# A change to a kernel

A Trainium2 kernel in Tile. Each change is traced through the code before it is run; then its result is given, and at the end why.

## The inputs

From the reference program:

~~~python
D_MODEL = 2048
BATCH = 1
SEQ = 256
DEPTH = 1
GLA_HEADS = 4
GLA_DK = D_MODEL // 8
GLA_DV = D_MODEL // 4
GLA_KEY = GLA_HEADS * GLA_DK
GLA_VAL = GLA_HEADS * GLA_DV
GLA_GATE_RANK = 16
GLA_TAU = 16.0
GLA_CHUNK = 64
HY_WIDTH = D_MODEL
HY_ORDER = 2
HY_SHORT = 3
HY_EMB = 33
HY_FILTER_HIDDEN = 64
HY_FAST_DECAY = 0.3
HY_SLOW_DECAY = 1.5
HY_DECAY_TARGET = 1e-2
HY_FILTER_OUT = HY_ORDER * 2 * HY_WIDTH
N_BRANCH = 2
D_FF = 4 * D_MODEL
LN_EPS = 1e-5
DEEPNORM_ALPHA = (2 * DEPTH) ** 0.25
DEEPNORM_BETA = (8 * DEPTH) ** -0.25
IN_SPLIT_SIZES = (GLA_KEY, GLA_KEY, GLA_VAL, GLA_VAL, GLA_GATE_RANK, GLA_GATE_RANK, 3 * HY_WIDTH, N_BRANCH * D_MODEL)
IN_WIDTH = sum(IN_SPLIT_SIZES)
kernel_name = 'hybrid_gla_hyena_deepnorm_block'
~~~

The reference program's inputs, by name, type and shape:

~~~text
x: float32 [1, 256, 2048]
w_in: float32 [1, 2048, 16416]
gla_wa2_f: float32 [1, 16, 1024]
gla_ba_f: float32 [1, 1024]
gla_wa2_b: float32 [1, 16, 1024]
gla_ba_b: float32 [1, 1024]
gla_norm_g: float32 [1, 2048]
w_gla_o: float32 [1, 2048, 2048]
hy_conv_w: float32 [1, 3, 6144]
hy_conv_b: float32 [1, 6144]
hy_w1: float32 [1, 33, 64]
hy_b1: float32 [1, 64]
hy_w2: float32 [1, 64, 64]
hy_b2: float32 [1, 64]
hy_w3: float32 [1, 64, 64]
hy_b3: float32 [1, 64]
hy_w4: float32 [1, 64, 8192]
hy_b4: float32 [1, 8192]
hy_freq: float32 [1, 64]
hy_skip: float32 [1, 2, 2048]
w_hy_o: float32 [1, 2048, 2048]
w_out: float32 [1, 2048, 2048]
ln1_g: float32 [1, 2048]
ln1_b: float32 [1, 2048]
w_ff1: float32 [1, 2048, 8192]
w_ff2: float32 [1, 8192, 2048]
ln2_g: float32 [1, 2048]
ln2_b: float32 [1, 2048]
~~~

## The kernel

This version passes the check below. Parts that the changes do not touch are left out, as marked.

~~~python
import math
from collections import deque
from contextlib import ExitStack, nullcontext
import concourse.bass as bass
import concourse.tile as tile
from concourse import mybir
from concourse._compat import with_exitstack
F32 = mybir.dt.float32
F32R = mybir.dt.float32r
I32 = mybir.dt.int32
AF = mybir.ActivationFunctionType
ALU = mybir.AluOpType
DRAM = bass.MemoryType.DRAM
P = 128
D = 2048
L = 256
NT = L // P
KT = D // P
HEADS = 4
D_FF = 4 * D
LN_EPS = 1e-5
ALPHA = 2.0 ** 0.25
# ... lines 23 to 28 stand in the diff
FF_PAIRS = W_OUT_END + LEAD
SLOTS = D_FF // P - LEAD
RUNS = ((0, 4, 1, 0), (4, 13, 0, 0), (13, 23, 1, 4), (23, 33, 0, 9), (33, 43, 1, 14), (43, 52, 0, 19), (52, SLOTS, 1, 24))
FORMED = dict(zip((5, 6, 8, 9, 10, 14, 15, 17, 19, 20, 24, 25, 27, 29, 30, 34, 35, 37, 39, 40, 44, 45, 47, 49, 50, 53, 54,
                   SLOTS + 1), range(LEAD // 2, D_FF // P // 2)))
OPENING = 5
PIECES = tuple((k, 1) for k in range(6)) + tuple((k, 2) for k in range(6, KT, 2))
TWO_PI = 2.0 * math.pi
RED_C1 = 6.28125
RED_C2 = float.fromhex("0x1.fb4p-10")
RED_C3 = TWO_PI - RED_C1 - RED_C2
MAGIC = 1.5 * 2.0 ** 23
PI_LO = 3.1415925
@with_exitstack
def block_kernel(
    ctx: ExitStack,
    tc: tile.TileContext,
    x: bass.AP,
    first: bass.AP,
    wblk: bass.AP,
    wa2: bass.AP,
# ... lines 50 to 67 left out
):
    nc = tc.nc
    MM = nc.tensor.matmul
    base = ctx.enter_context(tc.tile_pool(name="base", bufs=1))
    wp = ctx.enter_context(tc.tile_pool(name="wp", bufs=2))
    mmp = ctx.enter_context(tc.tile_pool(name="mmp", bufs=4, space=bass.MemoryType.PSUM))
    sdp = ctx.enter_context(tc.tile_pool(name="sdp", bufs=4, space=bass.MemoryType.PSUM))
    drp = ctx.enter_context(tc.tile_pool(name="drp", bufs=1, space=DRAM))
    def psum_main(name):
        return mmp.tile([P, 512], F32, tag="mm", name=name)
    def psum_side(name):
        return sdp.tile([P, 512], F32, tag="sd", name=name)
    def split_hi_lo(hi, lo, src):
        return (nc.scalar.copy(hi, src),
                nc.vector.tensor_tensor(lo, src, hi.bitcast(F32), op=ALU.subtract))
    nblk = wblk.shape[0]
    queue = deque()
    fetched = [0]
    stop_at, last_low = [W_OUT_END - 3], [None]
    def fetch():
        n = fetched[0]
        if n >= stop_at[0]:
            return
        fetched[0] = n + 1
        raw = wp.tile([P, D], F32, tag="raw", bufs=3, name=f"raw{n}")
        nc.sync.dma_start(raw, wblk[n])
        parts = []
        for h in range(2):
# ... lines 96 to 102 stand in the diff
    side = []
    clock = [0, 0]
    def later(d, fn):
        clock[1] += 1
        side.append((clock[0] + d, clock[1], fn))
    def pump():
        clock[0] += 1
        due = sorted((e for e in side if e[0] <= clock[0]), key=lambda e: e[:2])
        for e in due:
            side.remove(e)
        for e in due:
            e[2]()
    def drain():
        for e in sorted(side, key=lambda e: e[:2]):
            e[2]()
        side.clear()
    def next_block():
        fetch()
        return queue.popleft()
    FULL = slice(0, L)
    def channel_psum(name):
        return psum_main(name).rearrange("p (a b) -> p a b", a=2)
    def channel_products(ps, act, half, kts, ts=FULL, opens=True):
        hi, lo = half
        at = [(kt, slice(kt % 8 * P, (kt % 8 + 1) * P)) for kt in kts]
# ... lines 128 to 130 left out
        def low():
            for kt, js in at:
                MM(ps[:, 0, ts], lo[:, js], act[:, kt, 0, ts], start=False, stop=False)
        for part in (high, low) if kts[0] == 0 else (low, high):
# ... lines 135 to 139 left out
    def channel_sum(dst, ps, name, scale=1.0):
        low = base.tile([P, L], F32, tag="low", name=name)
        with tc.high_priority():
            nc.scalar.activation(low, ps[:, 1], AF.Copy, scale=scale)
            nc.vector.scalar_tensor_tensor(in_order(dst), by_parity(ps[:, 0]), scale, by_parity(low),
                                           op0=ALU.mult, op1=ALU.add)
    def channel_pair(act, name, dst, scale=1.0):
        for c in range(2):
            ps = channel_psum(f"{name}_{c}")
# ... lines 149 to 151 left out
            channel_sum(dst[:, c], ps, f"{name}_l{c}", scale)
# ... lines 153 to 160 left out
    def finish_block(ps, act, parts, n):
        for h in range(n):
            high_by_tokens(ps, act, parts[h], range(8 * h, 8 * h + 8), slice(P, L))
# ... lines 164 to 167 left out
    def token_half(pss, act, half, tbs, kt0, ends=(0, KT - 1), order=lambda ins: ins):
# ... lines 169 to 179 left out
    def token_products(pss, act, blocks, tbs, b0):
        for b, parts in enumerate(blocks):
            for h in range(2):
                token_half(pss, act, parts[h], tbs, (b0 + b) * 4 + h * 2)
    def token_group(act, name):
        pss = [psum_main(f"{name}_{tb}") for tb in range(NT)]
# ... lines 186 to 191 left out
    def rsqrt_eps(dst, src, scale, pool, name):
# ... lines 193 to 195 left out
        nc.scalar.activation(t, src, AF.Ln, scale=scale, bias=eps_sb)
        root = nc.scalar.activation(y, t, AF.Exp, scale=-0.5)
        nc.vector.tensor_scalar(v, src, scale, LN_EPS, op0=ALU.mult, op1=ALU.add)
        nc.vector.scalar_tensor_tensor(t, y, v, y, op0=ALU.mult, op1=ALU.mult)
        nc.vector.tensor_scalar(t, t, -0.5, 1.5, op0=ALU.mult, op1=ALU.add)
        nc.vector.tensor_tensor(dst, y, t, op=ALU.mult)
# ... lines 202 to 209 left out
    dfth = base.tile([P, 8, P], F32R, tag="dfth", name="dfth")
    dftl = base.tile([P, 8, P], F32R, tag="dftl", name="dftl")
    as_sb = base.tile([P, L], F32R, tag="as", name="as_sb")
    a_low = base.tile([P, L], F32, tag="low", name="a_low")
    a_sum = base.tile([P, 2, L], F32, tag="sum", name="a_sum")
# ... lines 215 to 221 left out
    open_ps += [psum_side(f"open{b}").rearrange("p (a b) -> p a b", a=2) for b in range(3, OPENING)]
    with tc.tile_pool(name="xp", bufs=1) as xp, tc.tile_pool(name="xq", bufs=1) as xq:
# ... lines 224 to 231 left out
                raw = wp.tile([P, D], F32, tag="raw", bufs=3, name=f"xw{k0}")
# ... lines 233 to 235 left out
        pw = psum_side("warm")
        for _ in range(2):
# ... lines 238 to 261 left out
        for k0, n in PIECES:
            raw = pieces[k0]
            kts = range(k0, k0 + n)
            split_hi_lo(xT[:, k0:k0 + n, 0], xT[:, k0:k0 + n, 1], raw[:, :, 0:L])
            w = raw[:, :, L:].rearrange("p k (b j) -> p k b j", b=OPENING)
            def split(hi, lo, w, first=0):
                nc.scalar.copy(hi, w)
                if first == 0:
                    low = hi[:, :, 0, 96:]
                    nc.vector.tensor_tensor(low, w[:, :, 0, 96:], low.bitcast(F32), op=ALU.subtract)
                bs = slice(1 - first, None)
                nc.vector.tensor_tensor(lo[:, :, bs], w[:, :, bs], hi[:, :, bs].bitcast(F32), op=ALU.subtract)
            if k0 == 0:
                hi, lo = places[0]
                for bs in (slice(0, 3), slice(3, OPENING)):
                    split(hi[:, :, bs], lo[:, :, bs], w[:, :, bs], bs.start and 1)
            elif k0 == 14:
                for i in range(n):
                    split(places[k0 + i][0], places[k0 + i][1], w[:, i:i + 1])
            else:
                split(places[k0][0], places[k0][1], w)
# ... lines 283 to 292 left out
    def mm3(ps, lh, ll, rh, rl, start, stop, hold=False):
        ins = MM(ps, lh, rl, start=start, stop=False)
        if hold:
            tc.keep_in_program_order(ins)
        MM(ps, lh, rh, start=False, stop=False)
        MM(ps, ll, rh, start=False, stop=stop)
    T_dram = {}
# ... lines 300 to 302 left out
    def filt_consts():
        raw = fp.tile([P, 8, P], F32, tag="w4", bufs=2, name="dftraw")
        nc.gpsimd.dma_start(raw, dft_in)
        split_hi_lo(dfth, dftl, raw)
        raw = fp.tile([P, 4, P], F32, tag="w4", bufs=2, name="eoraw")
        nc.gpsimd.dma_start(raw, eo_in)
        eoh, eol = (fp.tile([P, 4, P], F32R, tag=t, name=t) for t in ("eoh", "eol"))
        split_hi_lo(eoh, eol, raw)
# ... lines 311 to 314 left out
        nc.scalar.copy(ws, mw)
        nc.vector.tensor_tensor(ws[64:], mw[64:], ws[64:].bitcast(F32), op=ALU.subtract)
# ... lines 317 to 326 left out
    def filt_layer(l):
        def run():
            mw, mc, g = fst["mw"], fst["mc"], fst["g"]
            with tc.high_priority():
                gx = fp.tile([P, 512], F32R, tag="wb", name=f"gx{l}")
                gh, gl = gx[:, 0:L], gx[0:64, L:]
                nc.scalar.copy(gh, g)
                nc.vector.tensor_tensor(gl, g[0:64], gh[0:64].bitcast(F32), op=ALU.subtract)
                pm = psum_side(f"mlp{l}")
                MM(pm[:, 0:L], mw[:, l], gh, start=True, stop=False)
                MM(pm[:, 0:L], mw[0:64, l], gl, start=False, stop=True)
                a = fp.tile([P, L], F32, tag="sr", name=f"mlpa{l}")
                nc.vector.tensor_scalar(a, pm[:, 0:L], mc[:, l:l + 1], mc[:, 3:4], op0=ALU.add, op1=ALU.mult)
                n = fp.tile([P, L], F32, tag="ng", name=f"mlpn{l}")
                nc.vector.tensor_scalar(n, a, 1.0 / TWO_PI, MAGIC, op0=ALU.mult, op1=ALU.add)
                nc.vector.tensor_scalar(n, n, -MAGIC, None, op0=ALU.add)
                for cst in (RED_C1, RED_C2, RED_C3):
                    nc.vector.scalar_tensor_tensor(a, n, -cst, a, op0=ALU.mult, op1=ALU.add)
                nc.vector.tensor_scalar(a, a, PI_LO, -PI_LO, op0=ALU.min, op1=ALU.max)
                g2 = fp.tile([P, L], F32, tag="hx", bufs=2, name=f"mlpg{l}")
                nc.scalar.activation(g2, a, AF.Sin)
            fst["g"] = g2
        return run
    def filt_hidden():
# ... lines 351 to 354 left out
        nc.scalar.copy(l1, g)
# ... lines 356 to 360 left out
    def filt_time(c, o):
        def run():
            l1, l2 = fst["l"]
            if o == 0:
                dec = fp.tile([P, 4, CW], F32, tag="dec", name=f"dec{c}")
                nc.scalar.dma_start(dec, decay_in[:, :, c * CW:(c + 1) * CW])
                fst["dec"] = dec
            dec = fst["dec"]
            w4 = fp.tile([P, 2, 512], F32, tag="w4", bufs=2, name=f"w4_{c}{o}")
            nc.scalar.dma_start(w4, w4s[c * 2 + o])
            wa = fp.tile([P, 512], F32R, tag="wa", bufs=1, name=f"wa{c}{o}")
            wb = fp.tile([P, 512], F32R, tag="wb", bufs=1, name=f"wb{c}{o}")
            nc.scalar.copy(wa, w4[:, 0, :])
            nc.scalar.activation(wb, w4[:, 1, :], AF.Copy, scale=sgn_sb)
            nc.vector.tensor_tensor(wb, w4[:, 1, :], wb.bitcast(F32), op=ALU.subtract)
            pa = psum_side(f"ha{c}{o}")
            MM(pa, l1[:, 0:P], wa, start=True, stop=False)
            MM(pa, l2[:, 0:P], wb, start=False, stop=True)
            pb = psum_side(f"hb{c}{o}")
            MM(pb, l1[:, P:L], wa, start=True, stop=False)
            MM(pb, l2[:, P:L], wb, start=False, stop=True)
            h = fp.tile([P, 4, CW], F32, tag="h", name=f"h{c}{o}")
            pa, pb = (t.rearrange("p (d c) -> p d c", d=2) for t in (pa, pb))
            top, end = slice(0, 64), slice(64, P)
            nc.scalar.copy(h[top, 1:4:2], pa[top])
            nc.scalar.copy(h[end, 1:4:2], pa[end, ::-1])
            for r, src in ((0, top), (2, end)):
                for d, dst in enumerate((top, end)):
                    nc.scalar.copy(h[dst, r], pb[src, d])
            nc.vector.tensor_tensor(h, h, dec, op=ALU.mult)
            hx = fp.tile([P, 2, 4, CW], F32R, tag="hx", bufs=2, name=f"hx{c}{o}")
            split_hi_lo(hx[:, 0], hx[:, 1], h)
            fst[("h", c, o)] = hx
        return run
    def filt_freq(c, o):
        def run():
            hx = fst.pop(("h", c, o))
            eoh, eol = fst["eo"]
            top, end = slice(0, 64), slice(64, P)
            near, far = (psum_side(f"X{c}{o}{i}").rearrange("p (a c) -> p a c", a=2) for i in range(2))
            for ps, r0 in ((near, 0), (far, 2)):
                for i in range(2):
                    mm3(ps[:, i], eoh[:, r0 + i], eol[:, r0 + i], hx[:, 0, r0 + i], hx[:, 1, r0 + i], True, True)
            f = fp.tile([P, 2, CW], F32, tag="F", name=f"F{c}{o}")
            nc.scalar.copy(f, near)
            TT = nc.vector.tensor_tensor
            u = fp.tile([P, 4, CW], F32, tag="U", name=f"U{c}{o}")
            TT(u[:, 0:4:2], f, far, op=ALU.add)
            TT(u[:, 1], f[:, 0], far[:, 0], op=ALU.subtract)
            TT(u[top, 3], f[end, 1], far[end, 1], op=ALU.subtract)
            TT(u[end, 3], far[top, 1], f[top, 1], op=ALU.subtract)
            t = fp.tile([P, 2, 2, CW], F32, tag="T", bufs=2, name=f"T{c}{o}")
            TT(t[:, :, 0], u[:, 0:2], u[:, 2:4], op=ALU.add)
            TT(t[:, :, 1], u[:, 0:2], u[:, 2:4], op=ALU.subtract)
            g, half = divmod(c, 2)
            if half == 0:
                T_dram[(g, o)] = drp.tile([P, 2, 2, 2, CW], F32, tag=f"T{g}{o}", name=f"Td{g}{o}")
            td = T_dram[(g, o)].rearrange("(a k) r h s c -> r h k a (s c)", a=2)
            for ri in range(2):
                nc.gpsimd.dma_start(td[ri, half], t[ri * 64:ri * 64 + 64].rearrange("p a s c -> p a (s c)"))
        return run
    filt_consts()
    for l in range(3):
        later(1 + l, filt_layer(l))
    later(3, filt_hidden)
    for i in range(2 * NCH):
        c, o = divmod(i, 2)
        n = 4 + (i * 21) // 15
        later(n, filt_time(c, o))
        later(n + 2, filt_freq(c, o))
    pa = open_ps[0]
    nc.scalar.copy(a_low, pa[:, 1])
    nc.vector.tensor_tensor(in_order(a_sum[:, 0]), by_parity(pa[:, 0]), by_parity(a_low), op=ALU.add)
    nc.scalar.copy(as_sb, a_sum[:, 0])
    nc.vector.tensor_tensor(as_sb[64:96, :], a_sum[64:96, 0], as_sb[64:96, :].bitcast(F32), op=ALU.subtract)
# ... lines 436 to 441 left out
    for _ in range(2):
        fetch()
    for dst, nm, sc in ((q_sb, "q", 1.0 / 16.0), (k_sb, "k", 1.0)):
        for c2 in range(OPENING // 2 if nm == "q" else 0, 4):
            channel_pair(xT, f"{nm}{c2}", dst[:, 2 * c2:2 * c2 + 2, :], sc)
    g_sb = qp.tile([P, NT, D], F32, tag="G", name="g_sb")
    for g in range(4):
        ng = fp.tile([P, 512], F32, tag="ng", name=f"ng{g}")
        nc.scalar.dma_start(ng, norm_g[0:1, g * 512:(g + 1) * 512].broadcast_to([P, 512]))
        pss = token_group(xT, f"r{g}")
        for tb in range(NT):
# ... lines 453 to 463 left out
    tc.keep_in_program_order(nc.scalar.preload_act_table_set("natural_log_exp_and_others"))
# ... lines 465 to 468 left out
    def gla_gates(h):
        def run():
# ... lines 471 to 473 left out
            nc.scalar.copy(ws, wr)
            nc.vector.tensor_tensor(ws[32:64, :], wr[32:64, :], ws[32:64, :].bitcast(F32), op=ALU.subtract)
# ... lines 476 to 478 left out
            for d in range(2):
                nm = f"{h}{d}"
                pz = psum_side(f"z{nm}")
# ... lines 482 to 486 left out
                for c in range(2):
                    pzc = pz[:, c * L:(c + 1) * L]
                    bias = ba_sb[:, d, 2 * h + c:2 * h + c + 1]
                    nc.scalar.activation(a[:, c, :], pzc, AF.Abs, bias=bias)
                    nc.scalar.activation(m[:, c, :], pzc, AF.Relu, scale=-1.0 / TAU,
                                         bias=nba_sb[:, d, 2 * h + c:2 * h + c + 1])
                nc.scalar.activation(a, a, AF.Exp, scale=-1.0)
                nc.scalar.activation(a, a, AF.Ln, bias=ones_sb)
                nc.vector.scalar_tensor_tensor(m, a, -1.0 / TAU, m, op0=ALU.mult, op1=ALU.subtract)
# ... lines 496 to 515 left out
                for c in range(2):
                    t64 = slice(64 * inner, 64 * inner + 64)
                    nc.scalar.activation(e1[:, c, t64], b[:, c, t64], AF.Exp, bias=half[:, 1, c])
                for c in range(2):
                    for i in ((0, 1, 2) if d == 0 else (1, 2, 3)):
                        t64 = slice(64 * i, 64 * i + 64)
                        bias = half[:, 2, c] if i == outer else half[:, 0, c] if i == inner else total(i)[:, c]
                        nc.scalar.activation(e3[:, c, t64], b[:, c, t64], AF.Exp, scale=-1.0, bias=bias)
# ... lines 524 to 531 left out
                TT = nc.vector.tensor_tensor
                ends = slice(0, 3) if d == 0 else slice(1, 4)
                TT(kk[:, :, ends, :], k4[:, :, ends, :], e34[:, :, ends, :], op=ALU.mult)
                TT(kk[:, :, rest, :], k4[:, :, rest, :], e24[:, :, rest, :], op=ALU.mult)
                TT(ka, k4[:, :, end::2, :], e24[:, :, end::2, :], op=ALU.mult)
                def tot(chunk):
                    i = 64 * chunk + last
                    return e1[:, :, i:i + 1].broadcast_to([P, 2, 64])
                at = 0 if d == 0 else 2
                nxt = 3 - inner
                nc.scalar.copy(qx[:, :, at, :], q4[:, :, inner, :])
                TT(qx[:, :, 1, :], q4[:, :, nxt, :], tot(inner), op=ALU.mult)
                TT(qx[:, :, 2 - at, :], q4[:, :, rest, :], tot(nxt), op=ALU.mult)
                TT(qx[:, :, 2 - at, :], qx[:, :, 2 - at, :], tot(inner), op=ALU.mult)
                res.append((qi, kk, ka, qx))
            hst[h] = res
        return run
    def gla_scores(h):
        def run():
            (qf, kf, kaf, qxf), (qb, kb, kab, qxb) = hst.pop(h)
            st = gp.tile([P, NT, L], F32, tag="st", name=f"st{h}")
            for jb in range(NT):
                ps = psum_side(f"s{h}{jb}")
                lo, hi = 2 * jb, 2 * jb + 1
                far_keys, far_out, far_q = (kf, ps[:, 64:256], qxf) if jb == 0 else (kb, ps[:, 0:192], qxb)
                one_keys, one_out, one_q = (kb, ps[:, 0:64], qb[:, :, 0:64]) if jb == 0 else (kf, ps[:, 192:256], qf[:, :, 192:256])
                for dst, lf, rf in (
                    (one_out, lambda c: one_keys[:, c, lo:hi + 1, :], lambda c: one_q[:, c]),
                    (ps[0:64, 256:320], lambda c: kaf[:, c, jb, :], lambda c: qf[:, c, lo * 64:(lo + 1) * 64]),
                    (ps[64:128, 320:384], lambda c: kab[:, c, jb, :], lambda c: qb[:, c, hi * 64:(hi + 1) * 64]),
                    (far_out, lambda c: far_keys[:, c, lo:hi + 1, :], lambda c: far_q[:, c]),
                ):
                    for c in range(2):
                        MM(dst, lf(c), rf(c), start=(c == 0), stop=(c == 1))
                own = jb * P
                nc.scalar.copy(st[:, jb], ps[:, 0:L])
                nc.vector.copy_predicated(st[0:64, jb, own:own + 64], mask_sb[0:64, :], ps[0:64, 256:320])
                nc.vector.copy_predicated(st[64:128, jb, own + 64:own + P], mask_sb[64:128, :], ps[64:128, 320:384])
            sth = gp.tile([P, NT, L], F32R, tag="sth", name=f"sth{h}")
            stl = gp.tile([P, NT, L], F32R, tag="stl", name=f"stl{h}")
            split_hi_lo(*(a.rearrange("p j (t m) -> p j t m", t=NT) for a in (sth, stl)),
                        st.rearrange("p j (m t) -> p j t m", t=NT))
            hst[("st", h)] = (sth, stl)
        return run
    def gla_out(h):
        def run():
            sth, stl = hst.pop(("st", h))
            vh, vl = v_sb.pop(h)
            y = gp.tile([P, NT, 512], F32, tag="y", name=f"y{h}")
            for ib in range(NT):
                po = psum_side(f"o{h}{ib}")
                for jb in range(NT):
                    cs = slice(ib * P, (ib + 1) * P)
                    mm3(po, sth[:, jb, cs], stl[:, jb, cs], vh[:, jb], vl[:, jb], jb == 0, jb == 1)
                ss = gp.tile([P, 1], F32, tag="ss", bufs=2, name=f"ss{h}{ib}")
                rs = gp.tile([P, 1], F32, tag="rsd", bufs=2, name=f"rs{h}{ib}")
                nc.scalar.activation(y[:, ib, :], po, AF.Square, accum_out=ss)
                hst["root"] = rsqrt_eps(rs, ss, 1.0 / 512.0, gp, f"rq{h}{ib}")
                nc.vector.scalar_tensor_tensor(
                    y[:, ib, :], po, rs, g_sb[:, ib, h * 512:(h + 1) * 512], op0=ALU.mult, op1=ALU.mult)
            for k2 in range(2):
                pt = psum_side(f"yt{h}{k2}")
                for kk in range(2):
                    for ib in range(NT):
                        kt = 2 * k2 + kk
                        nc.tensor.transpose(
                            pt[:, kk * L + ib * P:kk * L + (ib + 1) * P],
                            y[:, ib, kt * P:(kt + 1) * P], ident)
                s = slice(4 * h + 2 * k2, 4 * h + 2 * k2 + 2)
                split_hi_lo(yT[:, s, 0], yT[:, s, 1], pt.rearrange("p (a b) -> p a b", a=2))
        return run
    for h in range(HEADS):
        later(6 * h + GLA_LAG, gla_gates(h))
        later(6 * h + 4 + GLA_LAG, gla_scores(h))
        later(6 * h + 7 + GLA_LAG, gla_out(h))
    for h in range(HEADS):
        v2 = yT[:, 4 * h:4 * h + 4].rearrange("p k i l -> p (k i l)").rearrange("p (i t d) -> p i t d", i=2, t=NT)
        vh, vl = v2[:, 0], v2[:, 1]
        pss = token_group(xT, f"v{h}")
# ... lines 611 to 614 left out
        with tc.high_priority():
            for tb in range(NT):
                split_hi_lo(mixed[:, 0, tb], mixed[:, 1, tb], pss[tb])
# ... lines 618 to 625 left out
    for g in range(4):
        pss = token_group(xT, f"g1_{g}")
        mg = m_group(g)
        with tc.high_priority():
            nc.scalar.copy(mg[:, 0], pss[0])
            nc.vector.tensor_copy(mg[:, 1], pss[1])
    drain()
    gstk.close()
    with tc.issue_after(hst["root"].ins):
        for g in range(4):
            mg = m_group(g)
            nc.scalar.activation(mg, mg, AF.Sigmoid)
    hstk = ExitStack()
    hp = hstk.enter_context(tc.tile_pool(name="hp", bufs=1))
    cst = {}
    yh_dram = {}
    conv_sb = qp.tile([P, 4, 2 * 512], F32, tag="G", name="conv_sb")
    taps = conv_sb[:, 0:2].rearrange("p a b -> p (a b)").rearrange("p (a b) -> p a b", a=4)
    shifted = (conv_sb[:, 2:4].rearrange("p a (t d) -> p (a t) d", t=NT),
               hp.tile([P, 2 * NT, 512], F32, tag="shift", name="shift"))
# ... lines 646 to 750 stand in the diff
            for cc in range(2):
                for tb in range(NT):
                    nc.tensor.transpose(pt[:, cc * L + tb * P:cc * L + (tb + 1) * P], zf[:, tb, cc * P:(cc + 1) * P], ident)
            pt = pt.rearrange("p (a b) -> p a b", a=2)
            if c >= NCH - 2:
                split_hi_lo(yhT[:, 2 * c:2 * c + 2, 0], yhT[:, 2 * c:2 * c + 2, 1], pt)
                return
            yo = base.tile([P, 2, L], F32, tag="sum", name=f"yo{c}")
            nc.scalar.copy(yo, pt)
            def keep():
# ... lines 761 to 791 stand in the diff
            yr = hp.tile([P, 2, L], F32, tag=("v", "x1")[c % 2], name=f"yr{c}")
            nc.gpsimd.dma_start(yr, yh_dram[c])
            later(2, lambda: tc.keep_in_program_order(
                split_hi_lo(yhT[:, 2 * c:2 * c + 2, 0], yhT[:, 2 * c:2 * c + 2, 1], yr)[0]))
        return run
    for c in range(NCH - 2):
        later(1 + 2 * c, reload(c))
    g2_sb = qp.tile([P, 4, NT, 512], F32, tag="G", name="g2_sb")
    for g in range(4):
# ... lines 801 to 806 stand in the diff
        def run():
            mg = m_group(g)
            for k2 in range(2):
                pt = psum_side(f"mt{g}{k2}")
                for kk in range(2):
                    for tb in range(NT):
                        kt = 2 * k2 + kk
                        nc.tensor.transpose(
                            pt[:, kk * L + tb * P:kk * L + (tb + 1) * P],
                            mg[:, tb, kt * P:(kt + 1) * P], ident)
                s = slice(4 * g + 2 * k2, 4 * g + 2 * k2 + 2)
                split_hi_lo(mT[:, s, 0], mT[:, s, 1], pt.rearrange("p (a b) -> p a b", a=2))
        return run
    for g in range(4):
        pss = token_group(yhT, f"ho{g}")
        mg = m_group(g)
        for tb in range(NT):
            gt = g2_sb[:, g, tb]
            nc.vector.tensor_tensor(gt, gt, pss[tb], op=ALU.mult)
            nc.vector.tensor_tensor(mg[:, tb], mg[:, tb], gt, op=ALU.add)
        later(1, merged(g))
# ... lines 828 to 834 left out
    def load_rows(i0):
        rows = zr[:, 2:4]
        for i in range(2):
            nc.scalar.dma_start(rows[:, i, :], ln_rows[i0 + i:i0 + i + 1, :].broadcast_to([P, D]))
        return rows
    tc.keep_in_program_order(nc.scalar.preload_act_table_set("natural_log_exp_and_others"))
    def resident_pieces(parts, order=lambda ins: ins):
        for part in parts:
            n = fetched[0]
            fetched[0] = n + 1
            raw = wp.tile([P, D], F32, tag="raw", bufs=3, name=f"raw{n}")
            nc.sync.dma_start(raw, wblk[n])
            for h, (hi, lo) in enumerate(part):
                order(split_hi_lo(hi, lo, raw[:, h * 1024:(h + 1) * 1024])[1])
# ... lines 849 to 865 left out
    def norm_chunk(z, rows, tb, at, n, rs, nb):
# ... lines 867 to 870 left out
        scaled[tb] = nc.scalar.activation(zc, zc, AF.Identity, scale=rs, bias=nb)
# ... lines 872 to 874 left out
    def column_half(pss, act, half, ch, tbs, kt0, ends=(0, KT - 1), order=lambda ins: ins):
        hi, lo = half
        for j in range(2):
            kt = kt0 + j
            cs = slice(j * 512 + ch * 256, j * 512 + ch * 256 + 256)
# ... lines 880 to 886 left out
    def column_products(pss, act, blocks, tbs, b0):
        for ch in range(2):
            for b, parts in enumerate(blocks):
# ... lines 890 to 895 left out
    turn_b, turn_i = dfth, dftl
    for i, t in ((0, turn_b), (1, turn_i)):
        raw = ep.tile([P, 1024], F32, tag="wx", name=f"turn{i}")[:, 0:512].rearrange("p (a b) -> p a b", b=P)
        nc.scalar.dma_start(raw, ln_turn[i])
        nc.scalar.copy(t[:, 0:4], raw)
        if i == 0:
            nc.vector.tensor_tensor(t[32:64, 0:4], raw[32:64], t[32:64, 0:4].bitcast(F32), op=ALU.subtract)
    def add_mix(ps, tb, at, n):
        zc = z1[:, tb, at:at + n]
        nc.vector.scalar_tensor_tensor(zc, zc, ALPHA, ps, op0=ALU.mult, op1=ALU.add)
# ... lines 906 to 908 left out
        pss = token_group(mT, f"wo{g}")
        for tb in range(NT):
            add_mix(pss[tb], tb, g * 512, 512)
    x0 = tuple(ep.tile([P, D], F32R, tag=t, name=t) for t in ("xh", "xl"))
    parts = resident([x0] + halves(ep, "f", "wr1"))
    pss = [[psum_main(f"wo3_{tb}{ch}") for ch in range(2)] for tb in range(NT)]
# ... lines 915 to 918 left out
    for tb in range(NT):
# ... lines 920 to 927 left out
        for i, (dst, src) in enumerate(lows):
            if i == 3:
                with tc.issue_after(rooted[1].ins):
                    nc.scalar.copy(dst[0], src)
            with tc.issue_after((gathered if i < 2 else shifted)[1].ins):
                nc.vector.tensor_tensor(dst[1], src, dst[0].bitcast(F32), op=ALU.subtract)
        def turn(at, n):
            pt = psum_side(f"ht{tb}_{at}")
# ... lines 936 to 942 left out
            dst = [hT[:, k0:k0 + n // P, i, tb * P:(tb + 1) * P] for i in range(2)]
            src = pt[:, 0:n].rearrange("p (a b) -> p a b", b=P)
            if tb == 0 and at:
                if at < 1536:
                    nc.scalar.copy(dst[0], src)
                lows.append((dst, src))
            else:
                turned[tb] = split_hi_lo(dst[0], dst[1], src)
        for at, n in CHUNKS[:2 - 2 * tb]:
            zc = z1[:, tb, at:at + n]
            nc.vector.scalar_tensor_tensor(zc, zc, means[tb], rows1[:, 0, at:at + n], op0=ALU.subtract, op1=ALU.mult)
        for at, n in CHUNKS:
            norm_chunk(z1, rows1, tb, at, n, rs, nb)
            turn(at, n)
    def begin_three():
        blocks = [queue.popleft(), [], []]
        hx, lx = (ep.tile([P, D], F32R, tag=t, name=f"{t}_f") for t in ("xh", "xl"))
        at = 0
        for b in (1, 2):
            n = fetched[0]
            fetched[0] = n + 1
            raw = wp.tile([P, D], F32, tag="raw", bufs=3, name=f"raw{n}")
            nc.sync.dma_start(raw, wblk[n])
            for h in range(2):
                src = raw[:, h * 1024:(h + 1) * 1024]
                if b + h == 2:
                    hi, lo = hx[:, at:at + 1024], lx[:, at:at + 1024]
                    at += 1024
                    with tc.issue_after(scaled[0].ins):
                        nc.scalar.copy(hi, src)
                    with tc.issue_after(turned[1][1].ins):
                        nc.vector.tensor_tensor(lo, src, hi.bitcast(F32), op=ALU.subtract)
                elif b == 1:
                    hi, lo = weight_half(n, h)
                    split_hi_lo(hi, lo, src)
                else:
                    hi, lo = n, src
                blocks[b].append((hi, lo))
        begun = [(channel_psum(f"f0_{b // 2}_{b % 2}"), parts, 1 if b == 2 else 2) for b, parts in enumerate(blocks)]
        for at, size in CHUNKS:
            for ps, parts, n in begun:
                if at // P < 8 * n:
                    high_by_tokens(ps, hT, parts[at // 1024], range(at // P, (at + size) // P), slice(0, P))
        n, src = blocks[2][1]
        blocks[2][1] = weight_half(n, 1)
        split_hi_lo(*blocks[2][1], src)
# ... lines 989 to 993 left out
    def fa_slot(i):
        if fa[1] is None:
# ... lines 996 to 1002 left out
            ring[m] = wp.tile([P, D], F32, tag="raw", bufs=3, name=f"ring{m}")
        return ring[m]
    quad_tiles = [base.tile([P, 8, P], F32, tag=t, name=t + "_fr") for t in ("dfth", "dftl")]
    quad_tiles = [t[:, i:i + 4] for i in (0, 4) for t in quad_tiles]
    quad_tiles += [base.tile([P, 4, P], F32, tag="sum", name="sum_fr")]
# ... lines 1008 to 1010 left out
    def pin(ins):
        return tc.keep_in_program_order(ins) if pinned[0] else ins
    def VT(dst, a, b, op):
        return pin(nc.vector.tensor_tensor(dst, a, b, op=op))
    def cast(hi, src):
        return pin(nc.scalar.copy(hi, src))
    def rest(lo, src, hi):
        return VT(lo, src, hi.bitcast(F32), ALU.subtract)
    def quad_sum(i, c, ps, name):
        low = base.tile([P, L], F32, tag="low", name=name)
        dst = quads(i)[:, 2 * c:2 * c + 2][:, ::-1]
        halves = [a.rearrange("p (t j) -> p t j", j=P) for a in (ps[:, 0], low)]
        with tc.high_priority():
            cast(low, ps[:, 1])
            return VT(dst, halves[0], halves[1], ALU.add)
# ... lines 1026 to 1029 left out
    def forms(n):
        q, slot, plain = quads(n), fa_slot(n % 8), n >= SLOTS // 2
# ... lines 1032 to 1037 left out
        VT(t[:, 0:2], q[:, 0:1].broadcast_to([P, 2, P]), q[:, 1:3][:, ::-1], ALU.subtract)
        VT(q[:, 0], q[:, 1], t[:, 0], ALU.subtract)
        VT(t[:, 2], q[:, 3], q[:, 0], ALU.subtract)
        for part, c in ((q, slice(0, 4)), (t, slice(4, 7))):
            cast(hi[:, c], part)
            rest(lo[:, c], part, hi[:, c])
    class Rest:
        def __getitem__(self, at):
            _, kt, part, ts = at
# ... lines 1047 to 1052 left out
    def plain_split(p):
        raw, n = ring_tile(p), FF_PAIRS + 2 * p
# ... lines 1055 to 1057 left out
        at = slice(0, 1024), slice(1024, 1536)
        low = lo, hi[:, 1536:2048]
        for c in at:
            cast(hi[:, c], raw[:, c])
        for c, dst in zip(at, low):
# ... lines 1063 to 1089 left out
    def half_split(p, h):
        hi, lo = weight_half(FF_PAIRS + 1 + 2 * p, h)
        src = block_raw[p % 2][:, h * 1024:(h + 1) * 1024]
# ... lines 1093 to 1126 left out
    def form_products(pss, p, which, ks):
        begin, end, _, pair = run_of(p)
        slot = fa_slot((pair + p - begin) % 8)
# ... lines 1130 to 1151 left out
    def join_sums(g):
        def TT(dst, a, b, op):
            VT(dst, a, b, op)
# ... lines 1155 to 1168 left out
        pss = [psum_side(f"w{j}") if j not in (2, 3, 4) else psum_main(f"w{j}") for j in range(7)]
# ... lines 1170 to 1220 left out
    def sum_ff(ps, tb, at, n, order=lambda ins: ins):
        zc = z1[:, tb, at:at + n]
        order(nc.vector.tensor_tensor(zc, zc, ps, op=ALU.add))
    def add_ff(ps, tb, at, n, last=False, order=lambda ins: ins, summed=False):
# ... lines 1225 to 1244 left out
        pss = [psum_main(f"w2_3{g}_{tb}") for tb in range(NT)]
# ... lines 1246 to 1257 left out
    unit = base.tile([P, 8, P], F32R, tag="dfth", name="unit")[:, 0]
    nc.scalar.copy(unit, ident)
    left = [psum_main(f"w2_32_{tb}") for tb in range(NT)]
    keep = tc.keep_in_program_order
    def quarters(*tiles):
        at = [t[:, k:k + 1024] for t in tiles for k in range(0, t.shape[1], 1024)]
# ... lines 1264 to 1269 left out
    for tb in range(NT):
# ... lines 1271 to 1273 left out
    for tb in range(NT):
# ... lines 1275 to 1279 left out
    def store(tb, at, n, queue=nc.sync):
        queue.dma_start(out.rearrange("(p a) d -> a p d", p=P)[tb, :, at:at + n], z1[:, tb, at:at + n])
    ps = psum_main("w2_33_0")
# ... lines 1283 to 1288 left out
    pss = [psum_main(f"w2_33_1{ch}") for ch in range(2)]
# ... lines 1290 to 1292 left out
    for at, zc, wg, wb in chunks[:2]:
        nc.vector.scalar_tensor_tensor(zc, zc, means[0], wg, op0=ALU.subtract, op1=ALU.mult)
    for at, zc, wg, wb in chunks[2:]:
# ... lines 1296 to 1301 left out
    for at, zc, wg, wb in chunks[:2]:
        keep(nc.vector.scalar_tensor_tensor(zc, zc, rs, wb, op0=ALU.mult, op1=ALU.add))
        store(0, at, 512)
    add_ff(left[1], 1, 1024, 512, order=keep)
    for at, zc, wg, wb in chunks[2:]:
        keep(nc.vector.tensor_tensor(zc, zc, wg, op=ALU.mult))
# ... lines 1308 to 1313 left out
    for at, n in CENTRED[:3]:
# ... lines 1315 to 1334 left out
    for at, n in CENTRED[:3]:
# ... lines 1336 to 1338 left out
    for at, n in CENTRED:
# ... lines 1340 to 1343 left out
def _layout(a):
# ... lines 1345 to 1428 left out
    for r, taps in rows.items():
# ... lines 1430 to 1432 left out
    times = np.concatenate([4 * m + 1, 4 * m + 3, 4 * m, 4 * m + 2])
# ... lines 1434 to 1473 left out
~~~

## The check

Each version is built for the chip and then run in the instruction-level simulator with its race detector on. The run must end, and the outputs must be finite and agree with the reference within bounds. A version can fail by a data race, a semaphore race, a deadlock, NaN or inf, wrong values, a read of memory that it has not written, or a refusal by the build. The simulator fills memory that was never written with NaN and refuses most reads of bytes that still belong to an earlier tile. Tile gives a tile its slot at its first write; tiles of one tag take their slots in the order in which the code first writes them, while other ready work may be reordered; a deadlock over slots is found when the kernel is built.

## Change 1, to the kernel above

~~~diff
--- before.py
+++ after.py
@@ -23,6 +23,7 @@
 TAU = 16.0
 NCH = 8
 GLA_LAG = 3
+PACE = 1.75
 CW = D // NCH
 W_OUT_END = 177
 LEAD = 8
@@ -96,7 +97,26 @@
             hi, lo = weight_half(n, h)
             last_low[0] = split_hi_lo(hi, lo, raw[:, h * 1024:(h + 1) * 1024])[1]
             parts.append((hi, lo))
+            if paced[0]:
+                tc.keep_in_program_order(last_low[0])
+                fill()
         queue.append(parts)
+    paced, tick, budget, filling = [False], [0], [0.0], []
+    def work(at, cost, fn):
+        clock[1] += 1
+        filling.append((at, clock[1], cost, fn))
+    def on_time(at, cost, fn):
+        work(at, cost, lambda: tc.keep_in_program_order(fn()))
+    def fill(every=False):
+        tick[0] += 1
+        budget[0] = min(budget[0], PACE / 2) + PACE
+        while filling:
+            e = min(filling, key=lambda e: e[:2])
+            if not every and (e[0] > tick[0] or e[2] > budget[0]):
+                break
+            filling.remove(e)
+            budget[0] -= e[2]
+            e[3]()
     def weight_half(n, h):
         return (wp.tile([P, D // 2], F32R, tag="whi", bufs=3, name=f"whi{n}_{h}"),
                 wp.tile([P, D // 2], F32R, tag="wlo", bufs=3, name=f"wlo{n}_{h}"))
@@ -646,105 +666,96 @@
     def load_taps(i):
         return nc.sync.dma_start(conv_sb[:, 0:2].rearrange("p a b -> p (a b)"),
                                  conv_rows[i:i + 1, :].broadcast_to([P, 2048]))
-    def short_conv(pss, i, tag, name):
+    TT = nc.vector.tensor_tensor
+    def short_conv(at, pss, i, tag, name):
         y = hp.tile([P, NT, 512], F32, tag=tag, name=name)
         past, ahead = shifted[i % 2][:, 0:NT], shifted[i % 2][:, NT:]
         for j, dst in ((1, y), (0, past), (2, ahead)):
             for tb in range(NT):
-                nc.vector.tensor_tensor(dst[:, tb], pss[tb], taps[:, j], op=ALU.mult)
+                on_time(at, 0.68, lambda j=j, dst=dst, tb=tb: TT(dst[:, tb], pss[tb], taps[:, j], op=ALU.mult))
             if j == 1:
-                nc.vector.tensor_tensor(y, y, taps[:, 3:4].broadcast_to([P, NT, 512]), op=ALU.add)
-        for dst, src in (
-            (y[:, 1], past[:, 0]),
-            (y[1:P, 0], past[0:P - 1, 1]),
-            (y[:, 0], ahead[:, 1]),
-            (y[0:P - 1, 1], ahead[1:P, 0]),
-        ):
-            nc.gpsimd.dma_start(dst, src, accum_op=ALU.add)
-        if i + 1 < 12:
-            later(3, lambda: tc.keep_in_program_order(load_taps(i + 1)))
+                on_time(at, 1.2, lambda: TT(y, y, taps[:, 3:4].broadcast_to([P, NT, 512]), op=ALU.add))
+        def shift():
+            for dst, src in (
+                (y[:, 1], past[:, 0]),
+                (y[1:P, 0], past[0:P - 1, 1]),
+                (y[:, 0], ahead[:, 1]),
+                (y[0:P - 1, 1], ahead[1:P, 0]),
+            ):
+                nc.gpsimd.dma_start(dst, src, accum_op=ALU.add)
+            if i + 1 < 12:
+                tc.keep_in_program_order(load_taps(i + 1))
+        work(at, 0.0, shift)
         return y
-    def split_input(s, o, src):
-        z = tuple(hp.tile([P, NT, 512], F32R, tag=t, name=f"{t}{s}{o}") for t in ("zh", "zl"))
-        cst[("z", s, o)] = z
-        return split_hi_lo(z[0], z[1], src)
-    def hy_v(s):
-        return lambda: tc.keep_in_program_order(split_input(s, 0, cst.pop(("v", s)))[0])
-    def hy_load(s, o):
-        def run():
-            t = hp.tile([P, 2, 1024], F32, tag="Tl", name=f"Tl{s}{o}")
-            nc.gpsimd.dma_start(t, T_dram[(s, o)].rearrange("p r h s c -> p r (h s c)"))
-            cst[("T", s, o)] = t
-        return run
     def halves_of(ap):
         return ap.rearrange("p (h c) -> p h c", h=2)
+    def hy_load(s, o):
+        t = hp.tile([P, 2, 1024], F32, tag="Tl", name=f"Tl{s}{o}")
+        nc.gpsimd.dma_start(t, T_dram[(s, o)].rearrange("p r h s c -> p r (h s c)"))
+        cst[("T", s, o)] = t
+    def hy_input(s, o):
+        src = cst.pop(("v", s)) if o == 0 else cst[("x1", s)]
+        z = tuple(hp.tile([P, NT, 512], F32R, tag=t, name=f"{t}{s}{o}") for t in ("zh", "zl"))
+        cst[("z", s, o)] = z + (src,)
+        tc.keep_in_program_order(nc.scalar.copy(z[0], src))
+    def hy_low(s, o):
+        zh, zl, src = cst[("z", s, o)]
+        return TT(zl, src, zh.bitcast(F32), op=ALU.subtract)
     def hy_fwd(s, o):
-        def run():
-            zh, zl = cst.pop(("z", s, o))
-            x = hp.tile([P, 2, 2, 2, CW], F32, tag="X", name=f"X{s}{o}")
-            b = hp.tile([P, 2, 1024], F32, tag="pb", name=f"pb{s}{o}")
+        zh, zl, _ = cst.pop(("z", s, o))
+        x = hp.tile([P, 2, 2, 2, CW], F32, tag="X", name=f"X{s}{o}")
+        b = hp.tile([P, 2, 1024], F32, tag="pb", name=f"pb{s}{o}")
+        odds = []
+        for ri in range(2):
+            even, odd = psum_side(f"Ze{s}{o}{ri}"), psum_side(f"Zo{s}{o}{ri}")
+            for ps, i in ((even, 0), (odd, 1)):
+                mm3(ps, dfth[:, 2 * i + ri], dftl[:, 2 * i + ri], zh[:, i], zl[:, i], True, True, hold=True)
+            nc.scalar.copy(b[:, ri, 0:512], even)
+            odds.append(odd)
+        cst[("X", s, o)] = (x, b, odds)
+    def hy_sum(s, o, ri, k):
+        x, b, odds = cst[("X", s, o)]
+        return TT(x[:, ri, :, k], halves_of(b[:, ri, 0:512]), halves_of(odds[ri]), op=(ALU.add, ALU.subtract)[k])
+    def hy_mul(s, o, ri, k):
+        x, b, _ = cst[("X", s, o)]
+        t = cst[("T", s, o)]
+        x = x.rearrange("p r h k c -> p r (h k c)")
+        if ri == 0:
+            if k == 0:
+                cst[("a", s, o)] = hp.tile([P, 2, 1024], F32, tag="pa", name=f"pa{s}{o}")
+            b = cst[("a", s, o)]
+        else:
+            x = x[:, ::-1]
+        return TT(b[:, k], x[:, k], t[:, ri], op=ALU.mult)
+    def hy_join(s, o, k):
+        a, b = cst[("a", s, o)], cst[("X", s, o)][1]
+        return TT(a[:, k], a[:, k], b[:, k], op=(ALU.subtract, ALU.add)[k])
+    def hy_fold(s, o, k):
+        y = cst[("a", s, o)].rearrange("p r (h k c) -> p (r h) k c", h=2, k=2)
+        if k == 0:
+            cst[("W", s, o)] = hp.tile([P, 2, 4, CW], F32, tag="X", name=f"W{s}{o}")
+        w = cst[("W", s, o)]
+        return TT(w[:, k], y[:, :, 0], y[:, :, 1], op=(ALU.add, ALU.subtract)[k])
+    def hy_split(s, o, k):
+        w = cst[("W", s, o)].rearrange("p i (r h) c -> p (i r) (h c)", r=2)
+        if k == 0:
+            cst[("Y", s, o)] = tuple(hp.tile([P, 4, 512], F32R, tag=t, name=f"{n}{s}{o}")
+                                     for t, n in (("pb", "Yh"), ("pa", "Yl")))
+        yh, yl = cst[("Y", s, o)]
+        i = slice(2 * k, 2 * k + 2)
+        nc.scalar.copy(yh[:, i], w[:, i])
+        return TT(yl[:, i], w[:, i], yh[:, i].bitcast(F32), op=ALU.subtract)
+    def hy_inv(s, o):
+        yh, yl = cst.pop(("Y", s, o))
+        for i in range(2):
+            py = psum_side(f"yp{s}{o}{i}")
             for ri in range(2):
-                even, odd = psum_side(f"Ze{s}{o}{ri}"), psum_side(f"Zo{s}{o}{ri}")
-                for ps, i in ((even, 0), (odd, 1)):
-                    mm3(ps, dfth[:, 2 * i + ri], dftl[:, 2 * i + ri], zh[:, i], zl[:, i], True, True, hold=True)
-                e = b[:, ri, 0:512]
-                nc.scalar.copy(e, even)
-                for k, op in enumerate((ALU.add, ALU.subtract)):
-                    nc.vector.tensor_tensor(x[:, ri, :, k], halves_of(e), halves_of(odd), op=op)
-            cst[("X", s, o)] = (x, b)
-        return run
-    def hy_mul(s, o, ri):
-        def run():
-            x, b = cst[("X", s, o)]
-            t = cst[("T", s, o)]
-            x = x.rearrange("p r h k c -> p r (h k c)")
-            if ri == 0:
-                b, x = hp.tile([P, 2, 1024], F32, tag="pa", name=f"pa{s}{o}"), x
-                cst[("a", s, o)] = b
-            else:
-                x = x[:, ::-1]
-            for k in range(2):
-                nc.vector.tensor_tensor(b[:, k], x[:, k], t[:, ri], op=ALU.mult)
-        return run
-    def hy_join(s, o):
-        def run():
-            a, b = cst[("a", s, o)], cst.pop(("X", s, o))[1]
-            TT = nc.vector.tensor_tensor
-            TT(a[:, 0], a[:, 0], b[:, 0], op=ALU.subtract)
-            TT(a[:, 1], a[:, 1], b[:, 1], op=ALU.add)
-        return run
-    def hy_fold(s, o):
-        def run():
-            y = cst.pop(("a", s, o)).rearrange("p r (h k c) -> p (r h) k c", h=2, k=2)
-            w = hp.tile([P, 2, 4, CW], F32, tag="X", name=f"W{s}{o}")
-            for i, op in enumerate((ALU.add, ALU.subtract)):
-                nc.vector.tensor_tensor(w[:, i], y[:, :, 0], y[:, :, 1], op=op)
-            cst[("W", s, o)] = w
-        return run
-    def hy_split(s, o):
-        def run():
-            w = cst.pop(("W", s, o)).rearrange("p i (r h) c -> p (i r) (h c)", r=2)
-            yh, yl = (hp.tile([P, 4, 512], F32R, tag=t, name=f"{n}{s}{o}") for t, n in (("pb", "Yh"), ("pa", "Yl")))
-            for i in (slice(0, 2), slice(2, 4)):
-                split_hi_lo(yh[:, i], yl[:, i], w[:, i])
-            cst[("Y", s, o)] = (yh, yl)
-        return run
-    def hy_inv(s, o):
-        def run():
-            yh, yl = cst.pop(("Y", s, o))
-            g = cst.pop((("x1", "x2")[o], s))
-            for i in range(2):
-                py = psum_side(f"yp{s}{o}{i}")
-                for ri in range(2):
-                    k = 2 * i + ri
-                    mm3(py, dfth[:, 4 + k], dftl[:, 4 + k], yh[:, k], yl[:, k], ri == 0, ri == 1)
-                nc.vector.tensor_tensor(g[:, i], py, g[:, i], op=ALU.mult)
-            if o == 0:
-                split_input(s, 1, g)
-            else:
-                for i in range(2):
-                    later(1 + (2 - s // 3) * i, hy_turn(2 * s + i, g[:, :, i * CW:(i + 1) * CW]))
-        return run
+                k = 2 * i + ri
+                mm3(py, dfth[:, 4 + k], dftl[:, 4 + k], yh[:, k], yl[:, k], ri == 0, ri == 1)
+            cst[("py", s, o, i)] = py
+    def hy_gate(s, o, i):
+        g = cst[(("x1", "x2")[o], s)]
+        return TT(g[:, i], cst.pop(("py", s, o, i)), g[:, i], op=ALU.mult)
     def hy_turn(c, zf):
         def run():
             pt = psum_side(f"yT{c}")
@@ -761,31 +772,55 @@
                 yd = drp.tile([P, 2, L], F32, tag=f"yd{c}", name=f"yd{c}")
                 nc.gpsimd.dma_start(yd, yo)
                 yh_dram[c] = yd
-            later(1, keep)
+            work(tick[0] + 2, 0.0, keep)
         return run
     go_done = [0]
-    def gla_o_group():
+    def gla_o_group(at):
         g = go_done[0]
         go_done[0] += 1
         pss = token_group(yT, f"go{g}")
         mg = m_group(g)
         for tb in range(NT):
-            nc.vector.tensor_tensor(mg[:, tb], mg[:, tb], pss[tb], op=ALU.mult)
+            on_time(at, 0.68, lambda tb=tb: TT(mg[:, tb], mg[:, tb], pss[tb], op=ALU.mult))
+    PLAN = (
+        dict(load=3, input=6, low=7, fwd=7.5, sum=11, mul=12, join=15, fold=16, split=17.5, inv=18, gate=22),
+        dict(load=16.5, input=22.5, low=23, fwd=23.5, sum=26.5, mul=28, join=30.5, fold=35, split=36.5, inv=37,
+             gate=41, turn=43),
+    )
+    def unit_steps(at, s):
+        for o, plan in enumerate(PLAN):
+            t = {k: at + v for k, v in plan.items()}
+            work(t["load"], 0.0, lambda o=o: hy_load(s, o))
+            work(t["input"], 0.0, lambda o=o: hy_input(s, o))
+            on_time(t["low"], 1.2, lambda o=o: hy_low(s, o))
+            work(t["fwd"], 0.0, lambda o=o: hy_fwd(s, o))
+            for ri in range(2):
+                for k in range(2):
+                    on_time(t["sum"], 0.68, lambda o=o, ri=ri, k=k: hy_sum(s, o, ri, k))
+            for ri in range(2):
+                for k in range(2):
+                    on_time(t["mul"], 1.2, lambda o=o, ri=ri, k=k: hy_mul(s, o, ri, k))
+            for step, fn in (("join", hy_join), ("fold", hy_fold), ("split", hy_split)):
+                for k in range(2):
+                    on_time(t[step], 1.2, lambda o=o, k=k, fn=fn: fn(s, o, k))
+            work(t["inv"], 0.0, lambda o=o: hy_inv(s, o))
+            for i in range(2):
+                on_time(t["gate"], 0.68, lambda o=o, i=i: hy_gate(s, o, i))
+            if o:
+                g = cst[("x2", s)]
+                for i in range(2):
+                    work(t["turn"] + 2 * i, 0.0, hy_turn(2 * s + i, g[:, :, i * CW:(i + 1) * CW]))
     load_taps(0)
+    paced[0] = True
     for s in range(NCH // 2):
-        for k, n in enumerate(("v", "x1", "x2")):
+        t0 = None
+        for n, (k, d) in {"v": (0, 0), "x1": (1, 8), "x2": (2, 18.5)}.items():
             pss = token_group(xT, f"u{n}{s}")
-            cst[(n, s)] = short_conv(pss, 3 * s + k, n, f"c{n}{s}")
-            if k == 0:
-                later(9, hy_v(s))
-                times = (5, 10, 10, 11, 12, 13, 14, 15), (13, 17, 18, 19, 21, 22, 23, 25)
-                if s == NCH // 2 - 1:
-                    times = times[0], (13, 17, 18, 18, 19, 20, 21, 22)
-                for o, ds in enumerate(times):
-                    steps = (hy_load, hy_fwd, lambda s, o: hy_mul(s, o, 0), lambda s, o: hy_mul(s, o, 1), hy_join, hy_fold, hy_split, hy_inv)
-                    for d, step in zip(ds, steps):
-                        later(d, step(s, o))
-        gla_o_group()
+            if t0 is None:
+                t0 = tick[0]
+            cst[(n, s)] = short_conv(t0 + d, pss, 3 * s + k, n, f"c{n}{s}")
+        unit_steps(t0, s)
+        gla_o_group(t0 + 24)
     yhT = act_tile(base, "yT", "yh")
     def reload(c):
         def run():
@@ -801,6 +836,8 @@
         pss = token_group(xT, f"g2_{g}")
         for tb in range(NT):
             nc.scalar.activation(g2_sb[:, g, tb], pss[tb], AF.Sigmoid)
+    fill(every=True)
+    paced[0] = False
     drain()
     mT = act_tile(base, "xT", "mT")
     def merged(g):
~~~

### Trace

1. Hunks in order.
 - `PACE = 1.75` is added.
 - `fetch` pins the low split of each weight half and calls `fill()`. `work`, `on_time` and `fill` form a queue sorted by (`at`, sequence) with a Vector budget. Tags: `raw`, `whi`, `wlo` (3 slots each).
 - `short_conv` and the `hy_*` steps become deferred single operations (tags `v`, `x1`, `x2`, `shift`, `zh`, `zl`, `X`, `pb`, `pa`, `Tl`, all in `hp`, bufs=1). PSUM tags: `mm` and `sd`, 4 slots each.
 - `hy_turn` queues `keep` through `work(tick[0] + 2, ...)` (base tag `sum`). `gla_o_group(at)` defers its multiply.
 - `PLAN` and `unit_steps` replace `times`. `fill(every=True)` runs before `drain()`.

2. Names and closures. `paced, tick, budget, filling` are assigned after `def fetch` but before any fetch runs. `for j, dst`, `tb`, `o`, `ri`, `k` and `fn` are bound as lambda defaults; `pss`, `i`, `y`, `at` belong to one call. `g = cst[("x2", s)]` is read after the loop that fills it. `hy_turn` for c = 6, 7 reads `yhT`, defined after the unit loop; those calls are due at t0+43 and t0+45, while the loop ends at t0+24. All names exist at their first use.

3. Time base. A token group covers 2048 by 512 weights, four [128, 2048] blocks, so 8 ticks. A unit has four groups, 32 ticks, and the next unit's `t0` is 32 later. Vector cost per unit: 3 × 5.28 for the convolutions, 2 × 17.28 for the two orders, 1.36 for the gate product, 51.76 in all, against 32 × 1.75 = 56. Every single cost (at most 1.2) is below the smallest tick budget, so the head item never sticks.

4. Data order inside order 0 of a unit: conv 0, load 3, input 6, low 7, fwd 7.5, sum 11, mul 12, join 15, fold 16, split 17.5, inv 18, gate 22. Same-`at` items go by sequence, so both halves of a step precede the next step. `shift` shares `at` with its seven operations and comes last. Input at 6 is traced after the accumulate DMAs of `v`. Order 1 input (22.5) follows both gates of `x1` (22). Every reader is traced after its writer.

5. Shared single slots. `X`: X0 is last read by mul, W0 is written at fold, X1 at sum 26.5 after split 17.5. `pb`: read by join, then Yh at split, read by inv 18, next written by fwd 23.5. `pa`: read by fold, then Yl at split. Across units: W(s,1) is read at 36.5 and X(s+1,0) written at 43; Yh(s,1) is read by inv at 37 and pb(s+1,0) written at 39.5; Tl(s,1) is used at 28 and refilled at 35. `x1` of the next unit starts at 40, after low 23; `x2` at 50.5, after turn 45. None of these old tiles is read after its successor's first write.

6. Side PSUM. Does fwd of unit s+1 (39.5) run out of slots? inv of unit s (37) holds py0 and py1 until gate 41, and fwd takes even0, odd0, even1, odd1. Even0 is freed by `nc.scalar.copy(b[:, ri, 0:512], even)`, which needs no Vector work; even1 takes that slot and odd1 takes even1's after its copy, or a py slot after the gate. The gates need only inv, traced earlier, and precede the sums. At most py0, py1, odd0, odd1 are held: four, exactly the pool. Turn at 43 comes after the gates and finds space.

7. Main PSUM, the main deadlock suspicion. Four slots hold two groups; v, x1, x2, go alternate over pairs A, B, A, B, and v' needs pair A from x2, whose reads are due only at 18.5. The Vector chain is pinned, and the weight low at tick T writes the `wlo` slot of the half three before. With the two-block lead from `for _ in range(2): fetch()`, v' owns halves from t0+20, so x2 must be read out by tick t0+23.
 Steady unit by hand: v conv ticks 1–3; previous fold 4; previous split 5–6; low 7; x1 conv 8–10; previous gate 10–11; sums 11–12; mul 13–15; join 16; fold 17–18; at 18 the budget left is 1.165, below 1.2; split 19; x2 conv 20–22. It closes at 22, one tick inside. The first unit, with no backlog, also ends at 22. A shorter lead only adds slack. Go is read at 24–25 (limit 31), x1 by 10 (limit 15), v by 3 (limit 7).

8. PE holds. `mm3(..., hold=True)` pins the first forward matmul, which waits for `hy_low`, pinned behind weight lows that wait on token matmuls, some traced later. Would the pin stop those matmuls? If a pin were a full barrier on the engine, tick 24 of units 1 to 3 (low and fwd in one fill) would close a cycle. The change pins the weight low itself with `tc.keep_in_program_order(last_low[0])`, which suggests that a pin is not a full barrier on the engine; token matmuls then stay free to pass. The pin's definition is not printed, so a residue of doubt stays.

9. The `sum` tile. Turn 1 runs at relative tick 11 and queues `keep` at 13; turn 2 is also at 13 with an older sequence number, so yo(c+1) is traced before the DMA that reads yo(c). With one slot, the write of yo(c+1) must wait for that DMA. The DMA is on the gpsimd queue, needs only yo(c), and is not pinned behind the copy. It delays, with no cycle. Its bytes stay intact because release counts all accessors.

10. Tail. `reload(c)` reads `yh_dram[c]` for c up to 5; the last `keep` (unit 2) runs in the middle of unit 3, before the g2 groups. `yr` reuses `v` and `x1`, whose pinned last scalar reader (input 22.5) is traced at tick 23. `g2_sb` takes tag `G` after the taps' last reads and the last use of `shifted[0]`. If fetches stop, `fill(every=True)` emits the rest in order, before `drain()` and the `yhT` groups.

11. Operand rules. `hy_sum` has one PSUM input (odd) and one SBUF input; the gates likewise. Shapes match: [P, 2, 256] for sums, [P, 1024] for mul, [P, 4, 256] for fold. The arithmetic equals the removed code's, including `x[:, ::-1]` for ri = 1. The Trainium skill's PSUM page allows Vector at most one PSUM tensor input, which holds here.

12. Weighing. No wrong order of data and no unwritten read was found. The riskiest access is the deferred read of x2's PSUM pair, closed by the count in step 7 (done at tick 22 against 23). The remaining risk is a slot deadlock through the pinned chains of steps 7 and 8. The forecast is a pass.

Verdict before the run: it passes the check (chance of passing: 69 in 100).

### Result

The version deadlocked.

~~~text
DeadlockException: Deadlock detected!
Tile uv1_0_4928 (needed by I-4958, InstMatmult from kernel.py::197) is waiting for a slot of tag 'mm' of pool 'mmp' (bufs=4); all of that tag's slots are held by go0_0_4744, go0_1_4745, ux20_0_4593, ux20_1_4594.
Tile Tl10_5487 (needed by I-5488, InstDMACopy from kernel.py::694) is waiting for a slot of tag 'Tl' of pool 'hp' (bufs=1); all of that tag's slots are held by Tl01_4898.
Tile raw85_5026 (needed by I-5027, InstDMACopy from kernel.py::94) is waiting for a slot of tag 'raw' of pool 'wp' (bufs=3); all of that tag's slots are held by raw82_4885, raw83_4930, raw84_4982.
Tile whi82_1_4893 (needed by I-4895, InstTensorCopy from kernel.py::82) is waiting for a slot of tag 'whi' of pool 'wp' (bufs=3); all of that tag's slots are held by whi81_0_4850, whi81_1_4855, whi82_0_4887.
If the tiles on a line above must be live at the same time, raise bufs= for their tag or give some of them another tag.
  line 1507, in kernel: with tile.TileContext(nc, schedule_with_timeline_sim=True) as tc:
~~~

## Trying a fix

Line 1: `uv1_0` lacks an `mm` slot because `ux20_0`, `ux20_1` and the `go0` pair hold all four. Line 4: `whi82_1`, whose pinned low is traced at relative tick 24, waits for halves 81_0, 81_1 and 82_0, which `uv1` must read. So x2's convolution must be traced by tick 23. Step 7 counts order 0 as starting at tick 7, but `unit_steps(t0, s)` runs only after x2's group, at tick 16. `fill` has by then capped the unused budget. From tick 17, 15.92 of order 0 work sorts before 18.5, then 5.28 of convolution: 21.2 at 1.75 per tick ends at tick 28. The repair tried here is to queue the steps at `t0`. The early `g = cst[("x2", s)]` then has to become a lookup at run time. More slots would only hide the late queueing.

~~~diff
--- before.py
+++ after.py
@@ -808,7 +808,7 @@
                 on_time(t["gate"], 0.68, lambda o=o, i=i: hy_gate(s, o, i))
             if o:
-                g = cst[("x2", s)]
                 for i in range(2):
-                    work(t["turn"] + 2 * i, 0.0, hy_turn(2 * s + i, g[:, :, i * CW:(i + 1) * CW]))
+                    work(t["turn"] + 2 * i, 0.0,
+                         lambda i=i: hy_turn(2 * s + i, cst[("x2", s)][:, :, i * CW:(i + 1) * CW])())
     load_taps(0)
     paced[0] = True
@@ -819,6 +819,6 @@
             if t0 is None:
                 t0 = tick[0]
+                unit_steps(t0, s)
             cst[(n, s)] = short_conv(t0 + d, pss, 3 * s + k, n, f"c{n}{s}")
-        unit_steps(t0, s)
         gla_o_group(t0 + 24)
     yhT = act_tile(base, "yT", "yh")
~~~

With the steps queued at `t0`, order 0 spreads over ticks 7 to 20. Recounting `fill` puts x2's last product at tick 23 in unit 0 and again in units 1 to 3, just before the low of tick 24. The margin is nil but the count is fixed at trace time. In the failing run halves up to 82_0 got slots although `hy_fwd` had been traced, so PE pins do not stop token matmuls. A hidden slot wait or race in the later units remains possible. Chance of passing: 77 in 100.

The patched version passed the check.

The run confirms that queueing the steps early removes the deadlock over slots; the patched version was not run on a chip. It proves neither the recounted ticks nor, alone, the deferred lookup, which the move requires. The patch cures the fault for the check and gives up no part of the change. "order 0 spreads over ticks 7 to 20" is false: its gates run at tick 23 in unit 0 and 24 later. The tick counts rest partly on left-out lines of `token_group`.

## Why change 1 failed

The deciding rule is the code's `fill` order: entries go by planned time, not by the tick at which they were queued, and the Vector work queued through `on_time` is pinned behind the weight lows. A late entry with an early time therefore stands in front of a PSUM read-out. Before the change `short_conv` issued its products at once and the weight lows were not pinned.

On a chip. The build stops while the instructions are being ordered, so no program exists and nothing reaches a chip.

The trace in hindsight. Step 7 went wrong. It wrote "low 7; x1 conv 8–10 ... x2 conv 20–22" as if each step were queued at t0, and "The first unit, with no backlog, also ends at 22". Step 2 had noted that `g = cst[("x2", s)]` is read after the loop that fills it; that placement was the clue. Comparing `tick[0]` at the call `unit_steps(t0, s)` with load=3 would have shown the lateness before the run.

Step 7's limit of tick 23 was right. Its "x1 conv 8–10" is a tick early, because x1's products are queued only after the fill of t0+8 and start at t0+9; even in the patched version the first unit closes at 23, with no tick to spare. Its "Go is read at 24–25" is early for the same reason: go's products are queued after the fill of t0+24, so they are traced at 25 at the earliest, and by the recount at 25 and 26 in the patched units 1 to 3. Step 3's totals, 51.76 against 56, recount correctly but average over a unit and cannot show a burst. Steps 4, 5, 6, 9 and 10 quote planned times, and in the failing version these are not the ticks at which the late steps run; the order of writers and readers in step 4 still holds. Step 12's closing count falls with step 7. Step 8's barrier doubt is not what the message needs. Its "tick 24 of units 1 to 3" is false: in the failing version order 0's low and fwd are traced in one fill at tick 17, and in the patched one order 1's are traced together at tick 25 in those units.

To carry over. When work is queued with planned times into a budgeted scheduler, check at which tick each entry is added, not only its planned time. Late entries sorted by planned time can push a PSUM read-out past the point where pinned weight splits need that slot freed.
